# A change to a kernel

A Trainium2 kernel in raw Bass. Each change is traced through the code before it is run; then its result is given, and at the end why.

## The inputs

From the reference program:

~~~python
D_MODEL = 1024
BATCH = 1
SEQ = 512
DEPTH = 2
DEC_BATCH = 1
DEC_SEQ = 64
PAST_LEN = 128
CHUNK = 64
N_A = DEPTH // 2
N_B = DEPTH - N_A
RET_HEADS = 4
RET_DK = D_MODEL // RET_HEADS
RET_DV = 2 * RET_DK
RET_V = RET_HEADS * RET_DV
FOX_HEADS = 16
FOX_DH = D_MODEL // FOX_HEADS
FOX_W = FOX_HEADS * FOX_DH
D_FF = 2816
Q_BLOCK = 128
ROPE_BASE = 10000.0
EPS = 1e-6
kernel_name = "yoco_retention_fox_macaron_stream"
_drawn_inputs = setup_inputs
def setup_inputs(seed: int = 0) -> dict:
    key = jax.random.key(seed)
    ks = jax.random.split(key, 24)
    nrm = lambda k, shape, scale: jax.random.normal(k, shape, jnp.float32) * scale
    gain = lambda k, shape: 1.0 + 0.05 * jax.random.normal(k, shape, jnp.float32)
    return {
        'x_prompt': nrm(ks[0], (BATCH, SEQ, D_MODEL), 1.0),
        'x_sample': nrm(ks[1], (DEC_BATCH, DEC_SEQ, D_MODEL), 1.0),
        'state_ret': nrm(ks[2], (N_A, DEC_BATCH, RET_HEADS, RET_DK, RET_DV), 0.1),
        'cache_k': nrm(ks[3], (DEC_BATCH, PAST_LEN, FOX_HEADS, FOX_DH), 1.0),
        'cache_v': nrm(ks[4], (DEC_BATCH, PAST_LEN, FOX_HEADS, FOX_DH), 1.0),
        'cache_logf': jax.nn.log_sigmoid(3.0 + nrm(ks[5], (DEC_BATCH, PAST_LEN, FOX_HEADS), 1.0)),
        'ffn1_g': gain(ks[6], (DEPTH, D_MODEL)),
        'ffn1_w_in': nrm(ks[7], (DEPTH, D_MODEL, 2 * D_FF), D_MODEL ** -0.5),
        'ffn1_w_out': nrm(ks[8], (DEPTH, D_FF, D_MODEL), D_FF ** -0.5),
        'mix_g': gain(ks[9], (DEPTH, D_MODEL)),
        'ffn2_g': gain(ks[10], (DEPTH, D_MODEL)),
        'ffn2_w_in': nrm(ks[11], (DEPTH, D_MODEL, 2 * D_FF), D_MODEL ** -0.5),
        'ffn2_w_out': nrm(ks[12], (DEPTH, D_FF, D_MODEL), D_FF ** -0.5),
        'ret_w_in': nrm(ks[13], (N_A, D_MODEL, 2 * D_MODEL + 2 * RET_V), D_MODEL ** -0.5),
        'ret_gn_g': gain(ks[14], (N_A, RET_V)),
        'ret_w_out': nrm(ks[15], (N_A, RET_V, D_MODEL), RET_V ** -0.5),
        'kv_g': gain(ks[16], (D_MODEL,)),
        'fox_w_kvf': nrm(ks[17], (D_MODEL, 2 * FOX_W + FOX_HEADS), D_MODEL ** -0.5),
        'fox_b_f': jnp.linspace(1.0, 5.0, FOX_HEADS, dtype=jnp.float32) + nrm(ks[18], (FOX_HEADS,), 0.1),
        'fox_w_q': nrm(ks[19], (N_B, D_MODEL, FOX_W), D_MODEL ** -0.5),
        'fox_w_out': nrm(ks[20], (N_B, FOX_W, D_MODEL), FOX_W ** -0.5),
        'final_g': gain(ks[21], (D_MODEL,)),
    }
def setup_inputs(seed=0):
    import zlib
    import numpy as np
    out = dict(_drawn_inputs(seed))
    spreads = {}
    factors = {'state_ret': 6.378, 'cache_logf': 4.347}
    for name, (base, spread) in spreads.items():
        noise = np.random.default_rng([zlib.crc32(name.encode()), seed]).standard_normal(out[name].shape)
        drawn = base * np.exp(spread * noise) if base else spread * noise
        out[name] = __import__('jax').numpy.asarray(drawn.astype(out[name].dtype))
    for name, factor in factors.items():
        out[name] = (out[name] * factor).astype(out[name].dtype)
    return out
~~~

## The kernel

This version passes the check below. Parts that the changes do not touch are left out, as marked.

~~~python
from contextlib import ExitStack
import numpy as np
import concourse.bass as bass
from concourse import mybir
F32 = mybir.dt.float32
F32R = mybir.dt.float32r
BF16 = mybir.dt.bfloat16
I32 = mybir.dt.int32
ALU = mybir.AluOpType
ACT = mybir.ActivationFunctionType
AX_X = mybir.AxisListType.X
P = 128
D = 1024
# ... lines 14 to 20 stand in the diff
KF = FF // P
FF_PARTS = [(0, 12), (12, 10)]
HEADS = 4
DK, DV = D // HEADS, 2 * D // HEADS
CHUNK = 64
FOX_HEADS = 16
# ... lines 27 to 32 stand in the diff
KEYS = [128 * (i + 1) for i in range(4)]
SOFF = [0, 128, 384, 768]
PTOFF = [0, 512, 1024, 896]
# ... lines 36 to 41 stand in the diff
LEAST = -3e38
RSQRT_SEED = 1597463007.0
C_COS, C_SIN, C_ID, C_TRI, C_TRIS = 0, T, 2 * T, 2 * T + P, 2 * T + 2 * P
C_QDEC = C_TRIS + TS
C_KDEC = C_QDEC + HEADS * TS
C_GCH = C_KDEC + HEADS * TT
C_ALL = C_GCH + HEADS
G_FFN1, G_MIX, G_FFN2, G_KV, G_FIN, G_GN = 0, 16, 32, 48, 56, 64
G_ALL = 80
# ... lines 51 to 73 left out
def encoder(nc, A, O):
    sections = []
    def ffn_sections(name):
        for part, (_, n) in enumerate(FF_PARTS):
# ... lines 78 to 86 left out
    first, units_of, blocks, following, at = {}, {}, {}, {}, 0
    for n, (name, units, kt) in enumerate(sections):
        assert units % 4 == 0
        first[name], units_of[name], blocks[name] = at, units, kt
# ... lines 91 to 93 left out
    with ExitStack() as ctx:
        def sem(name):
            return ctx.enter_context(nc.semaphore(name))
        base = nc.sbuf_base + (-nc.sbuf_base) % 64
        place = {"fixed": base}
        def sb(region, name, shape, dt=F32):
            size = int(np.prod(shape[1:])) * mybir.dt.size(dt)
            off = place[region]
            place[region] = off + size + (-size) % 32
            assert place[region] <= nc.sbuf_usable_end, (name, place[region])
            return nc.alloc_sbuf_tensor_at(name, list(shape), dt, offset=off)
        h = sb("fixed", "h", [P, KD, T])
        xh = sb("fixed", "xh", [P, KD, T], F32R)
        xl = sb("fixed", "xl", [P, KD, T], F32R)
        raw = sb("fixed", "raw", [P, RAW, KMAX, P])
        wh = sb("fixed", "wh", [P, SPLIT, KMAX, P], F32R)
        wl = sb("fixed", "wl", [P, SPLIT, KMAX, P], F32R)
        rstd = sb("fixed", "rstd", [P, T])
        newt = sb("fixed", "newt", [P, T])
        ssq = sb("fixed", "ssq", [P, T])
        sq = sb("fixed", "sq", [P, T])
        const = sb("fixed", "const", [P, C_ALL])
        ones = sb("fixed", "ones", [P, P])
        gains = sb("fixed", "gains", [P, G_ALL])
        bf = sb("fixed", "bf", [FOX_HEADS, 1])
        idb = sb("fixed", "idb", [P, P], BF16)
        trib = sb("fixed", "trib", [P, P], BF16)
        trisb = sb("fixed", "trisb", [P, TS], BF16)
        scrap = sb("fixed", "scrap", [P, 1])
        ident = const[:, C_ID:C_ID + P]
        for region in ("ffn", "ret", "kv", "fox", "io"):
# ... lines 125 to 130 stand in the diff
        prod = sb("ffn", "prod", [P, 2, T])
        qk = sb("ret", "qk", [P, 4, T])
# ... lines 133 to 177 left out
        qpad = sb("fox", "qpad", [P, 2, 2, TP])
        qpad_s = sb("fox", "qpad_s", [P, 2, P])
# ... lines 180 to 190 stand in the diff
        kT_dram = nc.dram_tensor("kT_scratch", (D, T), F32, kind="Internal").ap()
        cum_dram = nc.dram_tensor("cum_scratch", (FOX_HEADS, T + PAST), F32, kind="Internal").ap()
        raw_ready = [sem(f"raw_ready{i}") for i in range(RAW)]
        hi_ready = sem("hi_ready")
# ... lines 195 to 207 stand in the diff
        ssq_ready = sem("ssq_ready")
        msum_ready = sem("msum_ready")
        newton = sem("newton")
# ... lines 211 to 214 left out
        act_ready = sem("act_ready")
# ... lines 216 to 243 left out
        kvtok_ready = sem("kvtok_ready")
# ... lines 245 to 275 left out
        foxh_ready = sem("foxh_ready")
# ... lines 277 to 286 stand in the diff
        def _(sp):
            def load(u, s, src, kt):
                if not (isinstance(u, int) and u < RAW):
                    sp.wait_ge(lo_ready, u - RAW + 1)
                sp.dma_start(raw[:, s % RAW, 0:kt, :], src).then_inc(raw_ready[s % RAW], 16)
            def tiles_of(w):
                return w.rearrange("(k p) (j n) -> j p k n", p=P, n=P)
            def ffn(w_in, w_out, name):
                w_in, w_out = tiles_of(w_in), tiles_of(w_out)
                for part, (j0, n) in enumerate(FF_PARTS):
                    u0, u1 = first[f"{name}_in{part}"], first[f"{name}_out{part}"]
# ... lines 298 to 305 stand in the diff
                        for s in range(4):
                            load(u1 + 4 * i + s, s, w_out[4 * i + s][:, j0:j0 + n, :], n)
            def plain(w, name):
# ... lines 309 to 322 stand in the diff
            with sp.Fori(0, HEADS) as hd:
                tiles = [c0 + w * hd + c for c0, w in ((0, 2), (KD, 2), (2 * KD, 4), (4 * KD, 4)) for c in range(w)]
                for s, j in enumerate(tiles):
                    load(RET + 20 * hd + s, s, ret_in[j], KD)
# ... lines 327 to 333 left out
            for n in range(2):
                sp.wait_ge(kT_stored[n], 16 * KD // 2)
# ... lines 336 to 344 left out
            def pair(t, b):
# ... lines 346 to 352 left out
                sp.dma_start(vp[:, b, 0:4, :], prompt_values[t]).then_inc(got, 16)
                sp.dma_start(vp[0:TS, b, 4, :], sample_values[t]).then_inc(got, 16)
                sp.dma_start(vp[:, b, 5, :], old_values[t]).then_inc(got, 16)
# ... lines 356 to 360 left out
            with sp.Fori(1, PAIRS // 2) as i:
                for b in range(2):
                    sp.wait_ge(av_done, 3 * (2 * i + b - 1))
                    pair(2 * i + b, b)
# ... lines 365 to 370 stand in the diff
                act.wait_ge(unit_done, u - SPLIT + 1)
            nc.scalar.copy(wh[:, s % SPLIT, 0:kt, :], raw[:, s, 0:kt, :]).then_inc(hi_ready, 1)
        def split_lo(dve, u, q, s, kt):
# ... lines 374 to 389 stand in the diff
                with eng.Fori(1, n4 - 1) as i:
                    four(i)
            four(n4 - 1, last=True)
        @block.scalar
        def _(act):
            n_x = [0]
            def x_tile(j, gain):
                n_x[0] += 1
                nc.scalar.activation(xh[:, j, :], h[:, j, :], ACT.Copy, scale=gains[:, gain + j:gain + j + 1]) \
                    .then_inc(xhi_ready, 1)
            def ffn(name, gain):
                for part, (j0, n) in enumerate(FF_PARTS):
                    u0, u1 = first[f"{name}_in{part}"], first[f"{name}_out{part}"]
                    def take_in(i, s):
                        act.wait_ge(taken, u0 + 4 * i + s + 1)
                        if s % 2 == 0:
                            nc.scalar.activation(silu[:, s // 2, :], gate[:, s // 2, :], ACT.Silu).then_inc(silu_ready, 1)
                        else:
                            nc.scalar.copy(acth[:, 2 * i + s // 2, :], prod[:, s // 2, :]).then_inc(act_hi, 1)
                    def take_out(i, s):
# ... lines 410 to 425 stand in the diff
                for s in range(12):
                    a = s + 2
                    split_hi(act, u0 + a, q0 + a // 4, a % 4, KD if a < 12 else 4)
                for t in range(TT):
                    act.wait_ge(vt_done, TT * hd + t + 1)
                    nc.scalar.copy(vtok[0:ROWS[t], t, :], ps[0:ROWS[t], 4 + t % 2, :]).then_inc(vtok_ready, 1)
                act.wait_ge(taken, u0 + 12)
                for f in range(4):
                    nc.scalar.activation(gT[:, f, :], gT[:, f, :], ACT.Silu).then_inc(gT_ready, 1)
                for t in range(TT):
                    act.wait_ge(o_done, TT * hd + t + 1)
                    nc.scalar.copy(otok[0:ROWS[t], t, :], ps[0:ROWS[t], O_BANK[t], :]).then_inc(otok_ready, 1)
# ... lines 438 to 499 left out
            def fox_pair(t, b, last=False):
# ... lines 501 to 513 left out
                nc.scalar.copy(xh[:, t, TP:T], ps[:, 6, 0:TS]).then_inc(foxh_ready, 1)
# ... lines 515 to 523 left out
            section(act, "fox_out", split_hi, lambda i, s: None)
            act.wait_ge(taken, first["fox_out"] + KD)
# ... lines 526 to 534 stand in the diff
            def x_tile(j, gain):
                n_x[0] += 1
# ... lines 537 to 550 stand in the diff
                    step(nc.vector.tensor_tensor(newt[:, :], rstd[:, :], rstd[:, :], ALU.mult))
                    step(nc.vector.scalar_tensor_tensor(newt[:, :], newt[:, :], -0.5, sq[:, :], ALU.mult, ALU.mult))
                    last = nc.vector.scalar_tensor_tensor(rstd[:, :], newt[:, :], 1.5, rstd[:, :], ALU.add, ALU.mult)
                    if n < 2:
# ... lines 555 to 566 stand in the diff
                    u0, u1, p0 = first[f"{name}_in{part}"], first[f"{name}_out{part}"], pairs[0]
                    def take_in(i, s):
# ... lines 569 to 602 stand in the diff
                    nc.vector.scalar_tensor_tensor(out, unit_psum(s), factor, rstd[:, :],
                                                   ALU.mult, ALU.mult).then_inc(taken, 1)
                for s in range(12):
# ... lines 606 to 609 left out
                    dve.wait_ge(unit_done, u0 + s + 1)
# ... lines 611 to 652 left out
                def step(instruction):
                    nonlocal n
                    n += 1
                    instruction.then_inc(gn_step, 1)
                    dve.wait_ge(gn_step, g0 + n)
# ... lines 658 to 697 left out
            def step(instruction):
                n_gate[0] += 1
                instruction.then_inc(gate_step, 1)
                dve.wait_ge(gate_step, n_gate[0])
# ... lines 702 to 827 left out
            def take_fox(i, s):
                take_h(first["fox_out"] + 4 * i + s, s, 4 * i + s, 1.0, None)
# ... lines 830 to 858 stand in the diff
                        else:
                            add.then_inc(ssq_ready, 1)
                            n_norm[0] += 1
            def h_taken(u0):
                return lambda j: pool.wait_ge(taken, u0 + j + 1)
            def ffn(name):
                for part, (j0, n) in enumerate(FF_PARTS):
                    p0 = n_pair[0]
                    pool.wait_ge(rstd_ready, n_norm[0])
                    with pool.Fori(0, n // 2) as i:
                        for b in range(2):
                            pool.wait_ge(silu_ready, p0 + 2 * i + b + 1)
# ... lines 871 to 878 stand in the diff
            state_s = O["state_ret_sample"][0, 0].rearrange("h (c p) e -> h p c e", p=P)
            def head_loads(hd):
                pool.dma_start(dm[:, :], A["decay_mask"][hd]).then_inc(head_in, 16)
                pool.dma_start(s0[:, :, :], state[hd]).then_inc(head_in, 16)
            def head(hd, last=False):
                for a in range(2):
                    pool.wait_ge(taken, RET + 20 * hd + 2 * a + 2)
# ... lines 886 to 941 left out
            def pad(t, b):
                for e in range(2):
                    r = slice(TS * e, TS * e + TS)
                    nc.gpsimd.tensor_copy(qpad[r, b, e, :], qT[r, t, 0:TP]).then_inc(qpad_ready, 1)
                    nc.gpsimd.tensor_copy(qpad_s[r, b, TS * e:TS * e + TS], qT[r, t, TP:T]).then_inc(qpad_ready, 1)
            pool.wait_ge(taken, first["q"] + 1)
            pad(0, 0)
            pool.wait_ge(taken, first["q"] + 2)
            pad(1, 1)
            with pool.Fori(1, PAIRS // 2) as i:
                for b in range(2):
                    pool.wait_ge(taken, first["q"] + 2 * i + b + 1)
                    pool.wait_ge(qk_done, 3 * (2 * i + b - 1))
# ... lines 955 to 966 stand in the diff
                pool.wait_ge(kv_stored[n], 32 * KD)
            pool.wait_ge(f_stored, 32)
        @block.tensor
        def _(pe):
            def product(out, terms, start, stop):
                for n, (w, x) in enumerate(terms):
                    for a, z in CUTS:
# ... lines 974 to 988 stand in the diff
            def x_arrives():
# ... lines 990 to 1030 stand in the diff
                for s in range(12):
                    unit(u0 + s, s, KD, xh, xl, x_arrives() if first_head and s == 0 else None)
                    if first_head and s == 0:
                        sum_partitions()
                pe.wait_ge(taken, u0 + 8)
                pe.wait_ge(rope_dve, 2 * hd + 2)
                pe.wait_ge(rope_pool, 2 * hd + 2)
                for t in range(TT):
# ... lines 1039 to 1042 left out
                    for f in range(4):
                        mm = nc.tensor.transpose(ps[0:r, 4 + t % 2, P * f:P * f + P], vT[:, f, P * t:P * t + r], ident)
# ... lines 1045 to 1124 left out
            for k in range(KD):
                mm = product(pair_psum(4), ((fwl[:, k, :], xh[:, k, :]), (fwh[:, k, :], xl[:, k, :]),
                                                (fwh[:, k, :], xh[:, k, :])), k == 0, k == KD - 1)
            mm.then_inc(f_done, 1)
            for s in range(4):
                unit(u0 + KD + s, s, KD, xh, xl)
                if s == 1:
                    pe.wait_ge(logf_ready, 1)
                    pe.wait_ge(fw_in, 32)
                    pe.wait_ge(kvtok_ready, 2 * KD)
                    for t in range(TT):
                        r = ROWS[t]
                        nc.tensor.transpose(ps[0:r, 6, FOX_HEADS * t:FOX_HEADS * (t + 1)], logf[:, P * t:P * t + r],
                                            ident[0:FOX_HEADS, 0:FOX_HEADS])
                    nc.tensor.transpose(ps[0:FOX_HEADS, 6, 128:256], clf[:, :], ident).then_inc(ft_done, 1)
                by_token(KD + s - 1, (s - 1) % 4)
            for s in range(4):
# ... lines 1142 to 1147 stand in the diff
                pe.wait_ge(qpad_ready, 4 * t + 4)
                for i in (0, 2, 1, 3):
                    bank, c0 = S_BANK[i]
                    out = ps[:, bank, c0:c0 + KEYS[i]]
                    nc.tensor.matmul(out, qpad[:, b, e, P * i:P * i + P], kTp[:, b, 0:KEYS[i]], start=True, stop=False)
                    mm = nc.tensor.matmul(out[:, KEYS[i] - P:], idb[:, :], trib[:, :], start=False, stop=True)
                mm.then_inc(qk_done, 1)
            def cached_keys(t, b, rounds):
                pe.wait_ge(pair_in[b], 16 * PAIR_LOADS * rounds)
                nc.tensor.transpose(ps[:, 7, 0:P], ckp[:, b, :], ident).then_inc(ckt_done, 1)
# ... lines 1158 to 1162 left out
            def values_head(t, b, e, start):
                def turn(i, j, bank):
                    c0 = (PTOFF[j] + P * (i - j)) % 512
                    return nc.tensor.transpose(ps[:, bank, c0:c0 + P], sc[:, e, SOFF[i] + P * j:SOFF[i] + P * j + P], ident)
# ... lines 1167 to 1191 left out
            def values_sample(t, b):
# ... lines 1193 to 1199 left out
                for e in range(2):
                    c = slice(TS * e, TS * e + TS)
                    nc.tensor.matmul(ps[c, 6, 0:TS], vp[:, b, 5, c], pts[:, 0, c], start=True, stop=False)
                    mm = nc.tensor.matmul(ps[c, 6, 0:TS], vp[0:TS, b, 4, c], pts[0:TS, 1, c], start=False, stop=True)
                mm.then_inc(av_done, 1)
            def fox_pair(t, b, rounds, start=False, last=False):
# ... lines 1206 to 1209 left out
                if not last:
                    pe.wait_ge(max_ready, 9 * t + 9)
                    cached_keys(t + 1, 1 - b, rounds + b)
# ... lines 1213 to 1218 stand in the diff
            for b in range(2):
                fox_pair(b, b, 1, b == 0)
            with pe.Fori(1, PAIRS // 2 - 1) as i:
                for b in range(2):
                    fox_pair(2 * i + b, b, i + 1)
            for b in range(2):
# ... lines 1225 to 1241 stand in the diff
_OUTS = [("y_prompt", (1, TP, D)), ("y_sample", (1, TS, D)), ("state_ret_prompt", (1, 1, HEADS, DK, DV)),
         ("k_prompt", (1, TP, FOX_HEADS, 64)), ("v_prompt", (1, TP, FOX_HEADS, 64)), ("logf_prompt", (1, TP, FOX_HEADS)),
         ("state_ret_sample", (1, 1, HEADS, DK, DV)), ("k_sample", (1, TS, FOX_HEADS, 64)),
         ("v_sample", (1, TS, FOX_HEADS, 64)), ("logf_sample", (1, TS, FOX_HEADS))]
def kernel(**inputs):
# ... lines 1247 to 1249 left out
    tables, mask = constant_tables()
# ... lines 1251 to 1258 left out
~~~

## The check

Each version is built for the chip and then run in the instruction-level simulator with its race detector on. The run must end, and the outputs must be finite and agree with the reference within bounds. A version can fail by a data race, a semaphore race, a deadlock, NaN or inf, wrong values, a read of memory that it has not written, or a refusal by the build. The simulator fills memory that was never written with NaN and refuses most reads of bytes that still belong to an earlier tile.

## Change 1, to the kernel above

~~~diff
--- before.py
+++ after.py
@@ -14,7 +14,7 @@
 KD = D // P
 TP, TS = 512, 64
 T = TP + TS
-TA = 320
+TA = 288
 CUTS = ((0, TA), (TA, T))
 PAST = 128
 FF = 2816
@@ -27,6 +27,9 @@
 PAIRS = FOX_HEADS // 2
 EPS = 1e-6
 RAW, SPLIT = 4, 2
+DEEP = 4
+NEWTON_STEPS = 10
+TAIL_STEPS = 13
 KMAX = 12
 TT = 5
 ROWS = [P, P, P, P, TS]
@@ -36,6 +39,7 @@
 S_BANK = [(0, 0), (1, 0), (0, 128), (2, 0)]
 STOFF = [0, 512, 896, 1152]
 O_BANK = [5, 6, 7, 4, 5]
+TAIL_DVE, TAIL_ACT, TAIL_ORDER = (0, 1, 4), (2, 3), (0, 2, 1, 3, 4)
 GN_STEPS = 2 * TT + 3 + 3 * 3
 PAIR_LOADS = 9
 NEG = -1e30
@@ -125,6 +129,7 @@
             place[region] = place["fixed"]
         acth = sb("ffn", "acth", [P, KMAX, T], F32R)
         actl = sb("ffn", "actl", [P, KMAX, T], F32R)
+        place["tail"] = place["ffn"]
         gate = sb("ffn", "gate", [P, 2, T])
         silu = sb("ffn", "silu", [P, 2, T])
         rsilu = sb("ffn", "rsilu", [P, 2, T])
@@ -180,11 +185,14 @@
         mx, nmx, rsum, rinv = [sb("fox", n, [P, 2, 5]) for n in ("mx", "nmx", "rsum", "rinv")]
         xtok = sb("io", "xtok", [P, TT, D])
         grow = sb("io", "grow", [G_ALL, P])
-        yT = sb("io", "yT", [P, KD, T])
-        ytok = sb("io", "ytok", [P, TT, D])
+        sqx = sb("io", "sqx", [P, KD // 2, T])
+        ytok = sb("tail", "ytok", [P, TT, D])
+        yT = sb("tail", "yT", [P, 2, T])
+        sq7 = sb("tail", "sq7", [P, T])
+        tv, ty, tn = [sb("tail", n, [P, TT]) for n in ("tv", "ty", "tn")]
         ps = ctx.enter_context(nc.psum_tensor("ps", [P, 8, 512], F32))
-        def unit_psum(s):
-            return pair_psum(2 * (s % 2))
+        def unit_psum(s, ring=2):
+            return pair_psum(2 * (s % ring))
         def pair_psum(bank):
             end = 512 * (bank + 1)
             return ps[:, :, :].rearrange("p b c -> p (b c)")[:, end - TA:end - TA + T]
@@ -195,13 +203,18 @@
         lo_ready = sem("lo_ready")
         unit_done = sem("unit_done")
         taken = sem("taken")
+        ident_in = sem("ident_in")
+        grow_in = sem("grow_in")
         const_in = sem("const_in")
-        x_in = sem("x_in")
+        x_in = [sem(f"x_in{i}") for i in range(2)]
+        masks_ready = sem("masks_ready")
         setup = sem("setup")
         gt_ready = sem("gt_ready")
         gains_ready = sem("gains_ready")
         xt_ready = sem("xt_ready")
-        h0_ready = sem("h0_ready")
+        h0_act = sem("h0_act")
+        h0_dve = sem("h0_dve")
+        sqx_ready = sem("sqx_ready")
         xhi_ready = sem("xhi_ready")
         x_ready = sem("x_ready")
         sq_step = sem("sq_step")
@@ -277,10 +290,20 @@
         fox_ready = sem("fox_ready")
         y_ready = sem("y_ready")
         yt_done = sem("yt_done")
-        ytok_act = sem("ytok_act")
-        ytok_dve = sem("ytok_dve")
+        ytok_ready = sem("ytok_ready")
+        sq7_ready = sem("sq7_ready")
+        tsum_ready = sem("tsum_ready")
+        tail_step = sem("tail_step")
+        y_dve = sem("y_dve")
+        y_act = sem("y_act")
         y_stored = sem("y_stored")
         block = ctx.enter_context(nc.Block())
+        def x_slot(j):
+            return ps[:, :, :].rearrange("p b c -> p (b c)")[:, 1024 * (1 + j % 3):1024 * (1 + j % 3) + T]
+        def on_dve(j):
+            return j % 3 == 2
+        def h0_arrives(eng, j):
+            eng.wait_ge(h0_dve if on_dve(j) else h0_act, j // 3 + 1 if on_dve(j) else j - (j + 1) // 3 + 1)
         def apart(eng):
             eng.wait_ge(setup, 1)
         @block.sync
@@ -298,8 +321,6 @@
                     def two_pairs(i):
                         for s in range(4):
                             load(u0 + 4 * i + s, s, w_in[j0 + 2 * i + s // 2 + KF * (s % 2)], KD)
-                    if u0 == 0:
-                        two_pairs(0)
                     with sp.Fori(int(u0 == 0), n // 2) as i:
                         two_pairs(i)
                     with sp.Fori(0, 2) as i:
@@ -309,14 +330,20 @@
                 with sp.Fori(0, 2) as i:
                     for s in range(4):
                         load(first[name] + 4 * i + s, s, w[4 * i + s], KD)
-            sp.dma_start(xtok[:, 0:4, :], A["x_prompt"][0].rearrange("(i p) d -> p i d", p=P)).then_inc(x_in, 16)
-            sp.dma_start(xtok[0:TS, 4, :], A["x_sample"][0]).then_inc(x_in, 16)
-            sp.dma_start(const[:, :], A["tables"]).then_inc(const_in, 16)
-            for g0, name in ((G_FFN1, "ffn1_g"), (G_MIX, "mix_g"), (G_FFN2, "ffn2_g"), (G_GN, "ret_gn_g")):
-                sp.dma_start(grow[g0:g0 + 16, :], A[name].rearrange("l (k p) -> (l k) p", p=P)).then_inc(const_in, 16)
-            for g0, name in ((G_KV, "kv_g"), (G_FIN, "final_g")):
-                sp.dma_start(grow[g0:g0 + 8, :], A[name].rearrange("(k p) -> k p", p=P)).then_inc(const_in, 16)
-            sp.dma_start(bf[:, :], A["fox_b_f"].rearrange("(h a) -> h a", a=1)).then_inc(const_in, 16)
+            def x_half(n):
+                c = slice(512 * n, 512 * n + 512)
+                sp.dma_start(xtok[:, 0:4, c], A["x_prompt"][0].rearrange("(i p) d -> p i d", p=P)[:, :, c]).then_inc(x_in[n], 16)
+                sp.dma_start(xtok[0:TS, 4, c], A["x_sample"][0][:, c]).then_inc(x_in[n], 16)
+            first_w = tiles_of(A["ffn1_w_in"][0])
+            sp.dma_start(const[:, C_ID:C_ID + P], A["tables"][:, C_ID:C_ID + P]).then_inc(ident_in, 16)
+            x_half(0)
+            load(0, 0, first_w[0], KD)
+            x_half(1)
+            load(1, 1, first_w[KF], KD)
+            load(2, 2, first_w[1], KD)
+            load(3, 3, first_w[KF + 1], KD)
+            sp.dma_start(const[:, 0:C_ID], A["tables"][:, 0:C_ID]).then_inc(const_in, 16)
+            sp.dma_start(const[:, C_TRI:C_ALL], A["tables"][:, C_TRI:C_ALL]).then_inc(const_in, 16)
             ffn(A["ffn1_w_in"][0], A["ffn1_w_out"][0], "ffn1_0")
             ret_in = tiles_of(A["ret_w_in"][0])
             ret_out = A["ret_w_out"][0].rearrange("(h k p) (j n) -> h j p k n", p=P, k=4, n=P)
@@ -365,6 +392,11 @@
             for s in range(4):
                 load(first["fox_out"] + 4 + s, s, out_w[4 + s], KD)
             ffn(A["ffn2_w_in"][1], A["ffn2_w_out"][1], "ffn2_1")
+            for n, t in enumerate(TAIL_ORDER):
+                sp.wait_ge(*((y_dve, TAIL_DVE.index(t) + 1) if t in TAIL_DVE else (y_act, TAIL_ACT.index(t) + 1)))
+                out = O["y_prompt"][0, P * t:P * t + P, :] if t < 4 else O["y_sample"][0]
+                sp.dma_start(out, ytok[0:ROWS[t], t, :]).then_inc(y_stored, 16)
+            sp.wait_ge(y_stored, 16 * TT)
         def split_hi(act, u, q, s, kt):
             act.wait_ge(raw_ready[s], 16 * q + 16)
             if not (isinstance(u, int) and u < SPLIT):
@@ -374,16 +406,21 @@
             dve.wait_ge(hi_ready, u + 1)
             nc.vector.tensor_tensor(wl[:, s % SPLIT, 0:kt, :], raw[:, s, 0:kt, :],
                                     wh[:, s % SPLIT, 0:kt, :].bitcast(F32), ALU.subtract).then_inc(lo_ready, 1)
-        def section(eng, name, split, take, after_first=None):
+        def section(eng, name, split, take, after_first=None, ahead=False):
             u0, n4 = first[name], units_of[name] // 4
             def four(i, last=False, start=False):
-                for s in range(4):
-                    a = s + 2
+                def split_at(a):
                     kt = following[name] if last and a >= 4 else blocks[name]
                     if kt is not None:
                         split(eng, u0 + 4 * i + a, u0 // 4 + i + a // 4, a % 4, kt)
-                    if start and s == 0 and after_first is not None:
-                        after_first()
+                for s in range(4):
+                    if not (start and ahead and s == 1):
+                        split_at(s + 2)
+                    if start and s == 0:
+                        if ahead:
+                            split_at(3)
+                        if after_first is not None:
+                            after_first()
                     take(i, s)
             four(0, start=True)
             if n4 > 2:
@@ -410,16 +447,39 @@
                         if part == 1 and gain is not None:
                             act.wait_ge(taken, u1 + 4 * i + s + 1)
                             x_tile(4 * i + s, gain)
-                    section(act, f"{name}_in{part}", split_hi, take_in)
+                        if part == 1 and gain is None and 4 * i + s >= 2:
+                            token_major(4 * i + s - 2)
+                    section(act, f"{name}_in{part}", split_hi, take_in, None, first[f"{name}_in{part}"] == 0)
                     section(act, f"{name}_out{part}", split_hi, take_out)
+            def token_major(j):
+                act.wait_ge(yt_done, j + 1)
+                nc.scalar.copy(ytok[:, 0:4, P * j:P * j + P], ps[:, 4 + 2 * (j % 2), :].rearrange("p (i d) -> p i d", i=4)) \
+                    .then_inc(ytok_ready, 1)
+                nc.scalar.copy(ytok[0:TS, 4, P * j:P * j + P], ps[0:TS, 5 + 2 * (j % 2), 0:P]).then_inc(ytok_ready, 1)
+            for g0, name in ((G_FFN1, "ffn1_g"), (G_MIX, "mix_g"), (G_FFN2, "ffn2_g"), (G_GN, "ret_gn_g")):
+                act.dma_start(grow[g0:g0 + 16, :], A[name].rearrange("l (k p) -> (l k) p", p=P)).then_inc(grow_in, 16)
+            for g0, name in ((G_KV, "kv_g"), (G_FIN, "final_g")):
+                act.dma_start(grow[g0:g0 + 8, :], A[name].rearrange("(k p) -> k p", p=P)).then_inc(grow_in, 16)
+            act.dma_start(bf[:, :], A["fox_b_f"].rearrange("(h a) -> h a", a=1)).then_inc(const_in, 16)
             act.wait_ge(gt_ready, 1)
-            nc.scalar.copy(gains[:, :], ps[:, 3, 0:G_ALL]).then_inc(gains_ready, 1)
+            nc.scalar.copy(gains[:, :], ps[:, 0, 0:G_ALL]).then_inc(gains_ready, 1)
             act.wait_ge(gains_ready, 1)
-            split_hi(act, 0, 0, 0, KD)
-            split_hi(act, 1, 0, 1, KD)
             for j in range(KD):
-                act.wait_ge(h0_ready, 2 * j + 2)
-                x_tile(j, G_FFN1)
+                if on_dve(j):
+                    act.wait_ge(h0_dve, j // 3 + 1)
+                    x_tile(j, G_FFN1)
+                else:
+                    act.wait_ge(xt_ready, j + 1)
+                    nc.scalar.copy(h[:, j, :], x_slot(j)).then_inc(h0_act, 1)
+                    nc.scalar.activation(xh[:, j, :], x_slot(j), ACT.Copy, scale=gains[:, G_FFN1 + j:G_FFN1 + j + 1]) \
+                        .then_inc(xhi_ready, 1)
+                if j == 1:
+                    split_hi(act, 0, 0, 0, KD)
+                if j == 4:
+                    split_hi(act, 1, 0, 1, KD)
+            for j in range(KD // 2):
+                h0_arrives(act, KD // 2 + j)
+                nc.scalar.activation(sqx[:, j, :], h[:, KD // 2 + j, :], ACT.Square).then_inc(sqx_ready, 1)
             ffn("ffn1_0", G_MIX)
             def head(hd, last):
                 u0, q0 = RET + 20 * hd, RET // 4 + 5 * hd
@@ -526,9 +586,13 @@
             for j in range(KD):
                 x_tile(j, G_FFN2 + KD)
             ffn("ffn2_1", None)
-            for t in range(TT):
-                act.wait_ge(yt_done, 2 * t + 1)
-                nc.scalar.copy(ytok[0:ROWS[t], t, 0:512], ps[0:ROWS[t], 4 + 2 * (t % 2), :]).then_inc(ytok_act, 1)
+            for j in range(KD - 2, KD):
+                token_major(j)
+            act.wait_ge(tail_step, TAIL_STEPS)
+            act.wait_ge(ytok_ready, 2 * KD)
+            for t in TAIL_ACT:
+                o = ytok[0:ROWS[t], t, :]
+                nc.scalar.activation(o, o, ACT.Copy, scale=ty[0:ROWS[t], t:t + 1]).then_inc(y_act, 1)
         @block.vector
         def _(dve):
             n_x, n_norm, n_newton = [0], [0], [0]
@@ -537,14 +601,14 @@
                 dve.wait_ge(xhi_ready, n_x[0])
                 nc.vector.scalar_tensor_tensor(xl[:, j, :], h[:, j, :], gains[:, gain + j:gain + j + 1],
                                                xh[:, j, :].bitcast(F32), ALU.mult, ALU.subtract).then_inc(x_ready, 1)
-            def make_rstd():
+            def make_rstd(bank=4):
                 n_norm[0] += 1
                 dve.wait_ge(msum_ready, n_norm[0])
                 def step(instruction):
                     n_newton[0] += 1
                     instruction.then_inc(newton, 1)
                     dve.wait_ge(newton, n_newton[0])
-                step(nc.vector.tensor_scalar(sq[:, :], pair_psum(4), 1.0 / D, EPS, ALU.mult, ALU.add))
+                step(nc.vector.tensor_scalar(sq[:, :], pair_psum(bank), 1.0 / D, EPS, ALU.mult, ALU.add))
                 step(nc.vector.tensor_scalar(rstd[:, :].bitcast(I32), sq[:, :].bitcast(I32), -0.5, RSQRT_SEED,
                                              ALU.mult, ALU.add))
                 for n in range(3):
@@ -555,12 +619,21 @@
                         step(last)
                 last.then_inc(rstd_ready, 1)
                 dve.wait_ge(rstd_ready, n_norm[0])
-            def take_h(u, s, j, scale, gain):
+            def take_h(u, s, j, scale, gain, ring=2):
                 dve.wait_ge(unit_done, u + 1)
-                nc.vector.scalar_tensor_tensor(h[:, j, :], unit_psum(s), scale, h[:, j, :],
+                nc.vector.scalar_tensor_tensor(h[:, j, :], unit_psum(s, ring), scale, h[:, j, :],
                                                ALU.mult, ALU.add).then_inc(taken, 1)
                 if gain is not None:
                     x_tile(j, gain)
+            def take_last(u, j, s):
+                take_h(u, s, j, 0.5, None)
+                dve.wait_ge(taken, u + 1)
+                if j == KD - 1:
+                    nc.vector.tensor_tensor(sq7[:, :], h[:, j, :], h[:, j, :], ALU.mult).then_inc(sq7_ready, 1)
+                if j >= 2:
+                    dve.wait_ge(yt_done, j - 1)
+                nc.vector.tensor_scalar(yT[:, j % 2, :], h[:, j, :], gains[:, G_FIN + j:G_FIN + j + 1], None, ALU.mult) \
+                    .then_inc(y_ready, 1)
             pairs = [0]
             def ffn(name, gain, factor=None):
                 for part, (j0, n) in enumerate(FF_PARTS):
@@ -569,34 +642,41 @@
                         b, a = s // 2, p0 + 2 * i + s // 2
                         dve.wait_ge(unit_done, u0 + 4 * i + s + 1)
                         if s % 2 == 0:
-                            nc.vector.tensor_tensor(gate[:, b, :], unit_psum(s), rstd[:, :], ALU.mult) \
+                            nc.vector.tensor_tensor(gate[:, b, :], unit_psum(s, DEEP), rstd[:, :], ALU.mult) \
                                 .then_inc(taken, 1)
                         else:
                             dve.wait_ge(rsilu_ready, a + 1)
-                            nc.vector.tensor_tensor(prod[:, b, :], unit_psum(s), rsilu[:, b, :], ALU.mult) \
+                            nc.vector.tensor_tensor(prod[:, b, :], unit_psum(s, DEEP), rsilu[:, b, :], ALU.mult) \
                                 .then_inc(taken, 1)
                             dve.wait_ge(act_hi, a + 1)
                             nc.vector.tensor_tensor(actl[:, 2 * i + b, :], prod[:, b, :],
                                                     acth[:, 2 * i + b, :].bitcast(F32), ALU.subtract).then_inc(act_ready, 1)
                     def take_out(i, s):
-                        take_h(u1 + 4 * i + s, s, 4 * i + s, 0.5, gain if part else None)
-                    section(dve, f"{name}_in{part}", split_lo, take_in, factor if part == 0 else None)
+                        if part == 1 and gain is None:
+                            take_last(u1 + 4 * i + s, 4 * i + s, s)
+                        else:
+                            take_h(u1 + 4 * i + s, s, 4 * i + s, 0.5, gain if part else None, DEEP)
+                    begins = first[f"{name}_in{part}"] == 0
+                    section(dve, f"{name}_in{part}", split_lo, take_in, factor if part == 0 else None, begins)
                     section(dve, f"{name}_out{part}", split_lo, take_out)
                     pairs[0] += n
             nc.vector.memset(ones[:, :], 1.0).then_inc(setup, 1)
-            dve.wait_ge(const_in, 16 * 8)
-            nc.vector.tensor_copy(idb[:, :], ident).then_inc(setup, 1)
-            nc.vector.tensor_copy(trib[:, :], const[:, C_TRI:C_TRI + P]).then_inc(setup, 1)
-            nc.vector.tensor_copy(trisb[:, :], const[:, C_TRIS:C_TRIS + TS]).then_inc(setup, 1)
             dve.wait_ge(gains_ready, 1)
-            split_lo(dve, 0, 0, 0, KD)
-            split_lo(dve, 1, 0, 1, KD)
             for j in range(KD):
-                dve.wait_ge(xt_ready, j + 1)
-                nc.vector.tensor_copy(h[:, j, 0:TP], ps[:, 4 + 2 * (j % 2), :]).then_inc(h0_ready, 1)
-                nc.vector.tensor_copy(h[:, j, TP:T], ps[:, 5 + 2 * (j % 2), 0:TS]).then_inc(h0_ready, 1)
+                if on_dve(j):
+                    dve.wait_ge(xt_ready, j + 1)
+                    nc.vector.tensor_copy(h[:, j, :], x_slot(j)).then_inc(h0_dve, 1)
+                h0_arrives(dve, j)
                 x_tile(j, G_FFN1)
-            ffn("ffn1_0", G_MIX, make_rstd)
+                if j == 1:
+                    split_lo(dve, 0, 0, 0, KD)
+                if j == 4:
+                    split_lo(dve, 1, 0, 1, KD)
+            ffn("ffn1_0", G_MIX, lambda: make_rstd(6))
+            dve.wait_ge(const_in, 16 * 3)
+            nc.vector.tensor_copy(idb[:, :], ident).then_inc(masks_ready, 1)
+            nc.vector.tensor_copy(trib[:, :], const[:, C_TRI:C_TRI + P]).then_inc(masks_ready, 1)
+            nc.vector.tensor_copy(trisb[:, :], const[:, C_TRIS:C_TRIS + TS]).then_inc(masks_ready, 1)
             def head(hd, first_head=False, last_head=False):
                 u0 = RET + 20 * hd
                 def scaled(out, s, factor):
@@ -830,29 +910,47 @@
             section(dve, "fox_out", split_lo, take_fox)
             for j in range(KD):
                 x_tile(j, G_FFN2 + KD)
+            nc.vector.memset(tv[:, :], 1.0).then_inc(tail_step, 1)
             ffn("ffn2_1", None, make_rstd)
-            make_rstd()
-            for j in range(KD):
-                nc.vector.scalar_tensor_tensor(yT[:, j, :], h[:, j, :], gains[:, G_FIN + j:G_FIN + j + 1], rstd[:, :],
-                                               ALU.mult, ALU.mult).then_inc(y_ready, 1)
-            for t in range(TT):
-                dve.wait_ge(yt_done, 2 * t + 2)
-                nc.vector.tensor_copy(ytok[0:ROWS[t], t, 512:], ps[0:ROWS[t], 5 + 2 * (t % 2), :]).then_inc(ytok_dve, 1)
+            n_tail = [1]
+            def tail(instruction):
+                n_tail[0] += 1
+                instruction.then_inc(tail_step, 1)
+                dve.wait_ge(tail_step, n_tail[0])
+            dve.wait_ge(tsum_ready, 1)
+            nc.vector.tensor_scalar(tv[:, 0:4], ps[:, 0, 0:4], 1.0 / D, EPS, ALU.mult, ALU.add).then_inc(tail_step, 1)
+            n_tail[0] += 1
+            tail(nc.vector.tensor_scalar(tv[0:TS, 4:5], ps[0:TS, 0, 4:5], 1.0 / D, EPS, ALU.mult, ALU.add))
+            tail(nc.vector.tensor_scalar(ty[:, :].bitcast(I32), tv[:, :].bitcast(I32), -0.5, RSQRT_SEED, ALU.mult, ALU.add))
+            for _ in range(3):
+                tail(nc.vector.tensor_tensor(tn[:, :], ty[:, :], ty[:, :], ALU.mult))
+                tail(nc.vector.scalar_tensor_tensor(tn[:, :], tn[:, :], -0.5, tv[:, :], ALU.mult, ALU.mult))
+                tail(nc.vector.scalar_tensor_tensor(ty[:, :], tn[:, :], 1.5, ty[:, :], ALU.add, ALU.mult))
+            assert n_tail[0] == TAIL_STEPS
+            dve.wait_ge(ytok_ready, 2 * KD)
+            for t in TAIL_DVE:
+                o = ytok[0:ROWS[t], t, :]
+                nc.vector.tensor_scalar(o, o, ty[0:ROWS[t], t:t + 1], None, ALU.mult).then_inc(y_dve, 1)
         @block.gpsimd
         def _(pool):
             n_sq, n_norm, n_pair = [0], [0], [0]
-            def sum_squares(ready):
+            def sum_squares(ready, from_act=0, tiles=KD):
                 if n_norm[0]:
                     pool.wait_ge(msum_ready, n_norm[0])
-                for j in range(KD):
-                    ready(j)
-                    out = sq if j else ssq
-                    nc.gpsimd.tensor_tensor(out[:, :], h[:, j, :], h[:, j, :], ALU.mult).then_inc(sq_step, 1)
-                    n_sq[0] += 1
-                    pool.wait_ge(sq_step, n_sq[0])
+                for j in range(tiles):
+                    square = sq[:, :]
+                    if from_act and j >= from_act:
+                        pool.wait_ge(sqx_ready, j - from_act + 1)
+                        square = sqx[:, j - from_act, :]
+                    else:
+                        ready(j)
+                        out = sq if j else ssq
+                        nc.gpsimd.tensor_tensor(out[:, :], h[:, j, :], h[:, j, :], ALU.mult).then_inc(sq_step, 1)
+                        n_sq[0] += 1
+                        pool.wait_ge(sq_step, n_sq[0])
                     if j:
-                        add = nc.gpsimd.tensor_tensor(ssq[:, :], ssq[:, :], sq[:, :], ALU.add)
-                        if j < KD - 1:
+                        add = nc.gpsimd.tensor_tensor(ssq[:, :], ssq[:, :], square, ALU.add)
+                        if j < tiles - 1:
                             add.then_inc(sq_step, 1)
                             n_sq[0] += 1
                             pool.wait_ge(sq_step, n_sq[0])
@@ -871,8 +969,8 @@
                             nc.gpsimd.tensor_tensor(rsilu[:, b, :], silu[:, b, :], rstd[:, :], ALU.mult) \
                                 .then_inc(rsilu_ready, 1)
                     n_pair[0] += n
-                sum_squares(h_taken(first[f"{name}_out1"]))
-            sum_squares(lambda j: pool.wait_ge(h0_ready, 2 * j + 2))
+                sum_squares(h_taken(first[f"{name}_out1"]), 0, KD - 1 if name == "ffn2_1" else KD)
+            sum_squares(lambda j: h0_arrives(pool, j), KD // 2)
             ffn("ffn1_0")
             state = A["state_ret"][0, 0].rearrange("h (c p) e -> h p c e", p=P)
             state_p = O["state_ret_prompt"][0, 0].rearrange("h (c p) e -> h p c e", p=P)
@@ -955,12 +1053,6 @@
                     pad(2 * i + b, b)
             sum_squares(h_taken(first["fox_out"]))
             ffn("ffn2_1")
-            for t in range(TT):
-                pool.wait_ge(ytok_act, t + 1)
-                pool.wait_ge(ytok_dve, t + 1)
-                out = O["y_prompt"][0, P * t:P * t + P, :] if t < 4 else O["y_sample"][0]
-                pool.dma_start(out, ytok[0:ROWS[t], t, :]).then_inc(y_stored, 16)
-            pool.wait_ge(y_stored, 16 * TT)
             pool.wait_ge(sp_stored, 16 * HEADS)
             pool.wait_ge(sn_stored, 16 * HEADS)
             for n in range(2):
@@ -974,15 +1066,16 @@
                         mm = nc.tensor.matmul(out[:, a:z], w, x[:, a:z],
                                               start=start and n == 0, stop=stop and n == len(terms) - 1)
                 return mm
-            def unit(u, s, kt, mh, ml, before_block=None):
+            def unit(u, s, kt, mh, ml, before_block=None, ring=2, behind=None):
                 pe.wait_ge(lo_ready, u + 1)
-                if not (isinstance(u, int) and u < 2):
-                    pe.wait_ge(taken, u - 1)
+                behind = ring if behind is None else behind
+                if not (isinstance(u, int) and u < behind):
+                    pe.wait_ge(taken, u - behind + 1)
                 for k in range(kt):
                     if before_block is not None:
                         before_block(k)
                     b = s % SPLIT
-                    mm = product(unit_psum(s), ((wl[:, b, k, :], mh[:, k, :]), (wh[:, b, k, :], ml[:, k, :]),
+                    mm = product(unit_psum(s, ring), ((wl[:, b, k, :], mh[:, k, :]), (wh[:, b, k, :], ml[:, k, :]),
                                                 (wh[:, b, k, :], mh[:, k, :])), k == 0, k == kt - 1)
                 mm.then_inc(unit_done, 1)
             n_x, n_norm, n_act = [0], [0], [0]
@@ -990,41 +1083,75 @@
                 n0 = n_x[0]
                 n_x[0] += KD
                 return lambda k: pe.wait_ge(x_ready, n0 + k + 1)
-            def sum_partitions():
+            def sum_partitions(bank=4):
                 n_norm[0] += 1
                 pe.wait_ge(ssq_ready, n_norm[0])
                 for a, z in CUTS:
-                    mm = nc.tensor.matmul(pair_psum(4)[:, a:z], ones[:, :], ssq[:, a:z], start=True, stop=True)
+                    mm = nc.tensor.matmul(pair_psum(bank)[:, a:z], ones[:, :], ssq[:, a:z], start=True, stop=True)
                 mm.then_inc(msum_ready, 1)
-            def units(name, mh, ml, arrives=None, norm=False):
+            def units(name, mh, ml, arrives=None, norm=False, ring=2, after_two=True):
                 u0, n4, kt = first[name], units_of[name] // 4, blocks[name]
                 def four(i, waits=None):
                     for s in range(4):
-                        unit(u0 + 4 * i + s, s, kt, mh, ml, waits if s == 0 else None)
-                        if waits is not None and norm and s == 0:
-                            sum_partitions()
+                        first_two = waits is not None and after_two and s < 2
+                        late = u0 == 0
+                        if waits is not None and norm and s == 2 + late and ring > 2:
+                            pe.wait_ge(newton, NEWTON_STEPS * (n_norm[0] - 1) + 1)
+                        unit(u0 + 4 * i + s, s, kt, mh, ml, waits if s == 0 else None, ring, 2 if first_two else None)
+                        if waits is not None and norm and s == late:
+                            sum_partitions(6 if late else 4)
                 four(0, arrives or (lambda k: None))
                 with pe.Fori(1, n4) as i:
                     four(i)
+            def last_out(name, n0, n):
+                u0 = first[name]
+                def turn(j):
+                    pe.wait_ge(y_ready, j + 1)
+                    if j >= 2:
+                        pe.wait_ge(ytok_ready, 2 * (j - 1))
+                    for t in range(TT):
+                        r = ROWS[t]
+                        out = ps[:, 4 + 2 * (j % 2), P * t:P * t + P] if t < 4 else ps[0:TS, 5 + 2 * (j % 2), 0:P]
+                        mm = nc.tensor.transpose(out, yT[:, j % 2, P * t:P * t + r], ident)
+                    mm.then_inc(yt_done, 1)
+                for j in range(KD):
+                    unit(u0 + j, j % 4, n, acth, actl, (lambda k: pe.wait_ge(act_ready, n0 + k + 1)) if j == 0 else None)
+                    if j:
+                        turn(j - 1)
+                pe.wait_ge(sq7_ready, 1)
+                pe.wait_ge(ssq_ready, n_norm[0] + 1)
+                pe.wait_ge(taken, u0 + KD)
+                for t in range(TT):
+                    r = ROWS[t]
+                    nc.tensor.matmul(ps[0:r, 0, t:t + 1], ssq[:, P * t:P * t + r], ones[:, 0:1], start=True, stop=False)
+                    mm = nc.tensor.matmul(ps[0:r, 0, t:t + 1], sq7[:, P * t:P * t + r], ones[:, 0:1], start=False, stop=True)
+                mm.then_inc(tsum_ready, 1)
+                turn(KD - 1)
             def ffn(name, norm=True):
                 for part, (j0, n) in enumerate(FF_PARTS):
-                    units(f"{name}_in{part}", xh, xl, x_arrives() if part == 0 else None, norm and part == 0)
+                    units(f"{name}_in{part}", xh, xl, x_arrives() if part == 0 else None, norm and part == 0, DEEP, part == 0)
                     n0 = n_act[0]
                     n_act[0] += n
-                    units(f"{name}_out{part}", acth, actl, lambda k: pe.wait_ge(act_ready, n0 + k + 1))
-            pe.wait_ge(const_in, 16 * 8)
-            nc.tensor.transpose(ps[:, 3, 0:G_ALL], grow[:, :], ident[0:G_ALL, 0:G_ALL]).then_inc(gt_ready, 1)
-            pe.wait_ge(x_in, 32)
+                    if name == "ffn2_1" and part == 1:
+                        last_out(f"{name}_out{part}", n0, n)
+                    else:
+                        units(f"{name}_out{part}", acth, actl, lambda k: pe.wait_ge(act_ready, n0 + k + 1), False, DEEP, False)
+            pe.wait_ge(ident_in, 16)
+            pe.wait_ge(grow_in, 16 * 6)
+            nc.tensor.transpose(ps[:, 0, 0:G_ALL], grow[:, :], ident[0:G_ALL, 0:G_ALL]).then_inc(gt_ready, 1)
             for j in range(KD):
-                if j >= 2:
-                    pe.wait_ge(h0_ready, 2 * (j - 1))
+                if j % 4 == 0:
+                    pe.wait_ge(x_in[j // 4], 32)
+                if j >= 3 and on_dve(j):
+                    pe.wait_ge(h0_dve, j // 3)
+                elif j >= 3:
+                    pe.wait_ge(xhi_ready, j - 2)
                 for t in range(TT):
                     r = ROWS[t]
-                    out = ps[:, 4 + 2 * (j % 2), P * t:P * t + P] if t < 4 else ps[:, 5 + 2 * (j % 2), 0:TS]
-                    mm = nc.tensor.transpose(out, xtok[0:r, t, P * j:P * j + P], ident[0:r, 0:r])
+                    mm = nc.tensor.transpose(x_slot(j)[:, P * t:P * t + r], xtok[0:r, t, P * j:P * j + P], ident[0:r, 0:r])
                 mm.then_inc(xt_ready, 1)
             pe.wait_ge(gains_ready, 1)
-            pe.wait_ge(setup, 4)
+            pe.wait_ge(setup, 1)
             ffn("ffn1_0")
             def head(hd, first_head=False):
                 u0 = RET + 20 * hd
@@ -1142,6 +1269,7 @@
                 unit(u0 + KD + 4 + s, s, KD, xh, xl)
                 by_token(KD + 3 + s, (s - 1) % 4)
             by_token(2 * KD - 1, 3)
+            pe.wait_ge(kvtok_ready, 4 * KD)
             ffn("ffn1_1", norm=False)
             units("q", xh, xl, x_arrives(), True)
             def scores_head(t, b, e):
@@ -1213,6 +1341,7 @@
                     scores_head(t + 1, 1 - b, 0)
                 values_head(t, b, 1, start)
                 values_sample(t, b)
+            pe.wait_ge(masks_ready, 3)
             pe.wait_ge(taken, first["q"] + KD)
             cached_keys(0, 0, 1)
             scores_head(0, 0, 0)
@@ -1225,17 +1354,6 @@
                 fox_pair(PAIRS - 2 + b, b, PAIRS // 2, last=b == 1)
             units("fox_out", xh, xl, lambda k: pe.wait_ge(fox_ready, 2 * k + 2))
             ffn("ffn2_1")
-            sum_partitions()
-            pe.wait_ge(y_ready, KD)
-            for t in range(TT):
-                r = ROWS[t]
-                for a in range(2):
-                    if t >= 2:
-                        pe.wait_ge((ytok_act, ytok_dve)[a], t - 1)
-                    for c in range(4):
-                        mm = nc.tensor.transpose(ps[0:r, 4 + 2 * (t % 2) + a, P * c:P * c + P],
-                                                 yT[:, 4 * a + c, P * t:P * t + r], ident)
-                    mm.then_inc(yt_done, 1)
 _INS = ["x_prompt", "x_sample", "state_ret", "cache_k", "cache_v", "cache_logf", "ffn1_g", "ffn1_w_in", "ffn1_w_out",
         "mix_g", "ffn2_g", "ffn2_w_in", "ffn2_w_out", "ret_w_in", "ret_gn_g", "ret_w_out", "kv_g", "fox_w_kvf",
         "fox_b_f", "fox_w_q", "fox_w_out", "final_g"]
~~~

### Trace

1. The hunks in diff order.
 - `TA` goes from 320 to 288, which moves `CUTS` and `pair_psum`.
 - Constants `DEEP`, `NEWTON_STEPS`, `TAIL_STEPS` and the `TAIL_*` tuples are new.
 - Region `tail` starts after `acth`/`actl`; it holds `ytok`, `yT`, `sq7`, `tv`, `ty`, `tn`. `sqx` joins `io`.
 - `unit_psum` gains a ring. Semaphores are split: `ident_in`, `grow_in`, `x_in[2]`, `masks_ready`, `h0_act`/`h0_dve`, tail ones.
 - SP: x in halves, the first four weight loads by hand, late tables, y stores.
 - `section(ahead)`; ACT: gain loads, x tiles, `sqx`, `token_major`, tail scaling. DVE: `take_last`, late masks, tail rsqrt.
 - Pool: `sum_squares` with `from_act` and `tiles`; y stores removed.
 - PE: ring and `behind`, a `newton` wait, `last_out`, new x transposes, `kvtok_ready` and `masks_ready` waits.

2. `TA = 288`. `pair_psum(0)` starts at column 224: the first cut fills 224..511 of bank 0 and the second 0..287 of bank 1. `pair_psum(6)` ends at 3872 of 4096. Each cut stays in one bank, as the Trainium skill's PSUM page requires of a matmul.

3. Space. Fixed: `h`, `xh`, `xl` 55296; `raw` 24576; `wh`+`wl` 24576; four `[P, T]` 9216; `const` 1752×4 = 7008; the small ones 1536; total 122208. Tail: 55296 + 20480 + 4608 + 2304 + 96 = 82784. The sum is 204992, about 8000 below 208 KiB, before a small base. It fits unless the base is large.

4. x slots. `x_slot(j)` uses bank pairs 2, 4, 6 by j%3. PE at j=3 waits `xhi_ready` 1, at j=4 2, at j=6 4, at j=7 5; j=5 waits `h0_dve` 1. Each covers the slot's previous tile (j-3). ACT's copy to `h` precedes the activation that increments `xhi_ready`, and the skill calls the ScalarE queue strict FIFO. `h0_arrives` gives ACT counts 1, 2, 3, 4, 5, 6 for j=0,1,3,4,6,7 and DVE counts 1, 2 for j=2,5; these match the increments.

5. Can the start deadlock? PE transposes 0–2 with no slot wait. ACT does tiles 0 and 1, `split_hi(0)` on `raw_ready[0]`, then waits `h0_dve` 1. DVE does x tiles 0 and 1 and `split_lo(0)`, then copies tile 2 on `xt_ready` 3. No edge runs backwards. `load(0..3)` wait for nothing; their tiles 0, KF, 1, KF+1 are what `two_pairs(0)` loaded, and the Fori then starts at 1.

6. First units with `DEEP`. Unit 0 takes banks 0-1 after `gains_ready`, so the gain transpose in bank 0 has been read. It waits `x_ready` to 8, so units 1 and 2 and `sum_partitions(6)` find every x slot read. With `late` = 1 the sum follows unit 1, DVE reads it with `make_rstd(6)`, and unit 3 (banks 6-7) waits `newton` ≥ 1. That first step is the read of `pair_psum(6)`. DVE splits 2 and 3 before `make_rstd`: split 3 needs `unit_done` 2, which PE gives before the sum. ACT also performs splits 2 and 3 before `take_in(0, 0)`, and s==1 skips the repeat. No cycle.

7. Later norms. `make_rstd` increments `newton` 2 + 3 + 3 + 2 = 10 times, which agrees with `NEWTON_STEPS`. Non-late sections with `norm` sum in bank 4 after s=0, and with ring `DEEP` s=2, which owns banks 4-5, waits 10(n-1)+1.

8. Entry from ring 2 to ring 4: `behind` is 2 for s=0,1, so `taken` ≥ u0-1 and u0, covering banks 0-3. For s=2,3, whose banks 4-7 held other results, x_arrives has already waited for x tiles issued by ACT and DVE after those reads. Could the kv token copies come after the x tiles? The added `kvtok_ready, 4 * KD` answers that: the existing wait for 2·KD after eight tokens means two increments a token, hence 32 after sixteen. Its producers are left out, but the count agrees. From ring 4 to ring 2, `taken` ≥ u0-1 frees bank 4 (unit u0-2) before q's sum.

9. `sqx` lies at 20992..30208 of the overlay and meets `acth` tiles 9–11 and `actl` tiles 0,1. Can DVE overwrite `sqx[3]` early? `actl` 0 follows `rsilu_ready`, which Pool issues after `rstd_ready`, and that follows the `ssq_ready` of the add reading `sqx[3]`. Closed. `sqx` itself is written after `h0_arrives`.

10. Moved constants. `const_in` gets bf plus two SP loads: 48, DVE's wait before the masks. `ident` reaches DVE through `ident_in`, `gt_ready`, `gains_ready`. The rope on Pool waits `taken` of retention units, which DVE issues after its `const_in` wait. PE waits `masks_ready` 3 before fox. `grow_in` counts six DMAs, 96, and they cover all 80 rows.

11. `ytok` overlays `gate`, `silu`, `rsilu` and `prod`. ACT's first write waits `yt_done` 1, which needs `y_ready` 1 and so out1 unit 0, which waited on all the `act_ready`. Those buffers are dead by then. `tv` at 82688 is memset after `fox_out`; fox work precedes it by the `fox_ready` and `xhi_ready` chain. What kv stores still read at that offset is in left-out lines.

12. `last_out` uses ring 2, and so does `take_last`. Trip j=0: unit 0 only. Middle j=4: unit 4, then turn(3) waits `y_ready` 4 and `ytok_ready` 4 (tokens 0 and 1; bank 6 last held token 1). DVE at 4 waits `yt_done` 3, meaning turn(2), issued after unit 3. ACT at 4 does token 2 on `yt_done` 3. At the end: turn(6), the sums, then turn(7) on `ytok_ready` 12, tokens 0–5, which ACT reaches at its step 7. No cycle.

13. Sum of squares. Pool adds tiles 0–6 and `sq7` adds tile 7. For each t, start on `ssq`, stop on `sq7`, in bank 0 column t. A later start clears bits in that bank but not data, and the earlier group is already finished. PE waited `taken` u0+KD, so unit 6 has left bank 0.

14. Tail arithmetic. `tail_step`: memset 1, two reads 2 and 3, seed 4, nine more 13 = `TAIL_STEPS`. `tv[64:, 4]` holds 1.0, so the seed reads written bytes. The second read waits 3, so both `tv` writes are complete. The memset's WAW is far back, with many waits on later increments of the same FIFO queue between. `ty` is a `[r, 1]` fp32 scalar, legal on both engines. Scaling waits for `ytok_ready` 16 on both.

15. Stores. SP waits `y_dve` 1, `y_act` 1, `y_dve` 2, `y_act` 2, `y_dve` 3 for tiles 0, 2, 1, 3, 4, each produced in that order by one engine. The final 80 counts all five. Pool's old waits left together with its stores.

16. Weighing. No race, cycle or miscount was found in printed lines. The riskiest new access is unit 3 writing banks 6-7 over the first norm's sums; `pe.wait_ge(newton, NEWTON_STEPS * (n_norm[0] - 1) + 1)` closes it. What remains is the overlay against stores in left-out lines and the SBUF base. The forecast is a pass.

Verdict before the run: it passes the check (chance of passing: 80 in 100).

### Result

The version passed the check. It also gave the right result on a Trainium2 chip.

## Why change 1 passed

A near version failed with a data race:

~~~text
RaceCondition: Single-core race (core 0)
READ(ytok_130) without proper synchronization with prior op WRITE(ytok_130) which is Activation instruction #865, but this READ is only synchronized with Activation instructions through #864.
Prior Instruction I-3383 : ACT TensorCopy wait:S[yt_done]>=7 out=[dt.float32@ytok_130_set+768:[[5120, 128], [1024, 4], [1, 128]]] in=[dt.float32@ps_set+2048:[[4096, 128], [1, 512]]]  update:S[ytok_ready]++1
[cut]
~~~

From that version to this one:

~~~diff
--- before.py
+++ after.py
@@ -590,4 +590,5 @@
                 token_major(j)
             act.wait_ge(tail_step, TAIL_STEPS)
+            act.wait_ge(ytok_ready, 2 * KD)
             for t in TAIL_ACT:
                 o = ytok[0:ROWS[t], t, :]
~~~

Tightest place: the tail on ACT, which scales `ytok` in place right after `token_major` filled it. Queue order on ScalarE or VectorE does not make an earlier write visible. That rule follows from the message together with the one-line repair, and the Trainium skill agrees: it measures same-engine reads after writes as stale on VectorE, and a ScalarE accumulator output as stale in the next op's `scale`.

The line that holds it is `act.wait_ge(ytok_ready, 2 * KD)`. Each `token_major` increments `ytok_ready` twice, so 16 means all eight tokens have been written.

The near version lacks that line. Its prior write waits `yt_done` 7 and goes to offset 768 = 6 × 128, so it is token 6's first copy. `tail_step` does not cover it: when `tsum_ready` is raised, PE has waited only for `ytok_ready` 10, tokens 0 to 4. ACT's wait on `yt_done` 8 for token 7 brings only what PE had seen, `ytok_ready` 12, tokens 0 to 5. That fits "only synchronized with Activation instructions through #864", likely token 5's second copy.

The message does not name the reader. It is likely the first ACT scaling, t = 2, which reads all 1024 columns; the DVE scaling has its own wait on 16.

The trace in hindsight. The forecast was right. Step 14 decided it: "Scaling waits for `ytok_ready` 16 on both". That clause is short and does not say why `tail_step` 13 is not enough. Step 16 ranked unit 3 over the first norm's sums as riskiest, and the near version broke at the ACT scaling instead.

The recounts hold: 204992 bytes, 10 Newton steps, 13 tail steps, 48 on `const_in`, 96 on `grow_in`, 12 at `turn(7)`.

Step 4 rested on FIFO order for the copy before the activation. Steps 8, 10 and 11 leaned on left-out lines: `kvtok_ready` producers, the rope on Pool, kv stores. The pass settles these and the space doubt of step 3 for the simulator; the chip run gave the right result.

To carry over. When a change makes an engine rescale in place a buffer that the same engine has just filled, look for a wait on the semaphore of those writes up to the last one. A wait on another engine's chain covers, of the waiting engine's own writes, only those which that chain had itself waited for.
